# A change to a kernel

A Trainium2 kernel in raw Bass. Each change is traced through the code before it is run; then its result is given, and at the end why.

## The inputs

From the reference program:

~~~python
D_MODEL = 1024
BATCH = 1
SEQ = 256
DEPTH = 2
GRID_W = 64
RET_HEADS = 4
RET_DK = 128
RET_DV = 256
NA_HEADS = 16
NA_DH = 64
NA_WIN_ROWS = 8
NA_WIN_COLS = 16
ML_HEADS = 4
ML_DK = 128
ML_DV = 256
ML_CONV_W = 5
CHUNK = 128
D_FF = -(-8 * D_MODEL // (3 * 256)) * 256
ROPE_BASE = 10000.0
EPS = 1e-6
N_BRANCH = 3
RET_QK = RET_HEADS * RET_DK
RET_V = RET_HEADS * RET_DV
NA_W = NA_HEADS * NA_DH
ML_QK = ML_HEADS * ML_DK
ML_V = ML_HEADS * ML_DV
IN_SPLITS = (RET_QK, RET_QK, RET_V, RET_V, NA_W, NA_W, NA_W, ML_QK, ML_QK, ML_V, ML_V, 4 * ML_HEADS, N_BRANCH * D_MODEL)
IN_W = sum(IN_SPLITS)
kernel_name = "hybrid_retention_natten_mlstm_encoder"
_drawn_inputs = setup_inputs
def setup_inputs(seed: int = 0) -> dict:
    key = jax.random.key(seed)
    ks = jax.random.split(key, 24)
    f32 = jnp.float32
    def nrm(k, shape, scale):
        return jax.random.normal(k, shape, f32) * scale
    x = nrm(ks[0], (BATCH, SEQ, D_MODEL), 1.0)
    norm1_g = 1.0 + nrm(ks[1], (DEPTH, D_MODEL), 0.02)
    w_in = nrm(ks[2], (DEPTH, D_MODEL, IN_W), D_MODEL ** -0.5)
    gate_b = nrm(ks[3], (DEPTH, N_BRANCH * D_MODEL), 0.02)
    ret_base = jnp.log(2.0 ** (5.0 + jnp.arange(RET_HEADS, dtype=f32)) - 1.0)
    ret_decay_logit = ret_base[None, None, :] + nrm(ks[4], (DEPTH, 2, RET_HEADS), 0.1)
    na_rpb = nrm(ks[5], (DEPTH, NA_HEADS, 2 * NA_WIN_ROWS - 1, 2 * NA_WIN_COLS - 1), 0.02)
    ml_conv_w = nrm(ks[6], (DEPTH, ML_CONV_W, 2 * ML_QK), ML_CONV_W ** -0.5)
    ml_conv_b = nrm(ks[7], (DEPTH, 2 * ML_QK), 0.02)
    i_bias = nrm(ks[8], (DEPTH, 2, 1, ML_HEADS), 0.1)
    f_bias = jnp.linspace(3.0, 6.0, ML_HEADS, dtype=f32)[None, None, None, :] + nrm(ks[9], (DEPTH, 2, 1, ML_HEADS), 0.1)
    ml_gate_b = jnp.concatenate([i_bias, f_bias], axis=2)
    ml_norm_g = 1.0 + nrm(ks[10], (DEPTH, ML_V), 0.02)
    w_ret_o = nrm(ks[11], (DEPTH, RET_V, D_MODEL), RET_V ** -0.5)
    w_na_o = nrm(ks[12], (DEPTH, NA_W, D_MODEL), NA_W ** -0.5)
    w_ml_o = nrm(ks[13], (DEPTH, ML_V, D_MODEL), ML_V ** -0.5)
    w_out = nrm(ks[14], (DEPTH, D_MODEL, D_MODEL), D_MODEL ** -0.5)
    norm2_g = 1.0 + nrm(ks[15], (DEPTH, D_MODEL), 0.02)
    w_ffn_up = nrm(ks[16], (DEPTH, D_MODEL, 2 * D_FF), D_MODEL ** -0.5)
    w_ffn_down = nrm(ks[17], (DEPTH, D_FF, D_MODEL), D_FF ** -0.5)
    final_g = 1.0 + nrm(ks[18], (D_MODEL,), 0.02)
    return {"x": x, "norm1_g": norm1_g, "w_in": w_in, "gate_b": gate_b, "ret_decay_logit": ret_decay_logit,
            "na_rpb": na_rpb, "ml_conv_w": ml_conv_w, "ml_conv_b": ml_conv_b, "ml_gate_b": ml_gate_b,
            "ml_norm_g": ml_norm_g, "w_ret_o": w_ret_o, "w_na_o": w_na_o, "w_ml_o": w_ml_o, "w_out": w_out,
            "norm2_g": norm2_g, "w_ffn_up": w_ffn_up, "w_ffn_down": w_ffn_down, "final_g": final_g}
def setup_inputs(seed=0):
    import zlib
    import numpy as np
    out = dict(_drawn_inputs(seed))
    spreads = {}
    factors = {'gate_b': 8.0,
     'na_rpb': 35.311,
     'ml_conv_b': 7.303,
     'ml_norm_g': 6.225,
     'norm2_g': 2.674,
     'final_g': 8.469}
    for name, (base, spread) in spreads.items():
        noise = np.random.default_rng([zlib.crc32(name.encode()), seed]).standard_normal(out[name].shape)
        drawn = base * np.exp(spread * noise) if base else spread * noise
        out[name] = __import__('jax').numpy.asarray(drawn.astype(out[name].dtype))
    for name, factor in factors.items():
        out[name] = (out[name] * factor).astype(out[name].dtype)
    return out
~~~

## The kernel

This version passes the check below. Parts that the changes do not touch are left out, as marked.

~~~python
from contextlib import ExitStack
import numpy as np
import concourse.bass as bass
from concourse import mybir
F32 = mybir.dt.float32
F32R = mybir.dt.float32r
ALU = mybir.AluOpType
ACT = mybir.ActivationFunctionType
AX_X = mybir.AxisListType.X
P = 128
T = 256
NT = T // P
D = 1024
KD = D // P
DEPTH = 2
GRID_W = 64
ROWS = T // GRID_W
WIN_ROWS, WIN_COLS = 8, 16
RET_HEADS, NA_HEADS, ML_HEADS = 4, 16, 4
DK, DV, NA_DH = 128, 256, 64
CONV_W = 5
FF = 2816
EPS = 1e-6
# ... lines 24 to 26 left out
RQ, RK, RV, RG, NQ, NK, NV, MQ, MK, MV, MO, MGATE, MIX = np.cumsum(
    [0, 512, 512, 1024, 1024, 1024, 1024, 1024, 512, 512, 1024, 1024, 16]).tolist()
N512 = 512
UK = 2
# ... lines 31 to 36 stand in the diff
             + [("mix", MIX + j * N512) for j in range(6)]
             + [("mo", MO), ("mo", MO + N512), ("rg", RG), ("rg", RG + N512)])
# ... lines 39 to 43 left out
GROUPS = G_OUT + 2
GATE_OF = {"ret": 0, "na": 1, "ml": 2}
N_UP = FF // 256
UNITS = [("w", g, i) for g in range(GROUPS) for i in range(UPG)]
for c in range(N_UP + 1):
    UNITS += [("up", c, i) for i in range(UPG) if c < N_UP] + [("down", c - 1, i) for i in range(2) if c]
AT = {unit: v for v, unit in enumerate(UNITS)}
# ... lines 51 to 58 left out
def mixer_schedule():
    after = {}
    def put(slot, *step):
# ... lines 62 to 67 stand in the diff
        after.setdefault(2 * (S_NA + h) + 2, []).append(("na_exp", h))
    for h in range(NA_HEADS):
# ... lines 70 to 81 left out
    for half in range(2):
        put(2 * G_PROJ + 1, "turn", "ml", half)
        put(2 * G_PROJ + 4, "turn", "ret", half)
    for name, g, v in (("merged", G_OUT, AT[("w", G_OUT, 0)]), ("norm2", GROUPS, AT[("up", 0, 0)])):
# ... lines 86 to 92 stand in the diff
    return after
MIXER = mixer_schedule()
def up_banks(c):
    return (0, 1) if c % 2 == 0 else (2, 3)
def bank_uses():
# ... lines 98 to 102 left out
    def turn(name, half):
        for b in (2 * half, 2 * half + 1):
            use(b, "turn", name, b)
# ... lines 106 to 138 left out
USES = bank_uses()
N_COLS = 72
COL_NORM1, COL_NORM2, COL_ML, COL_CONV_W, COL_CONV_B = 0, 8, 16, 24, 64
COLUMN = {"norm1": COL_NORM1, "norm2": COL_NORM2, "ml": COL_ML}
BUFFER = {"norm1": 0, "na": 1, "ml": 0, "ret": 1, "merged": 0, "norm2": 1}
def trunk(nc, x_in, norm1_g, w_in, gate_b, ret_decay_logit, na_bias, ml_conv_w, ml_conv_b, ml_gate_b,
# ... lines 145 to 147 left out
    with ctx:
        def sb(name, shape, dtype=F32):
            return ctx.enter_context(nc.sbuf_tensor(name, shape, dtype))
        names = []
        def sem(name):
            s = ctx.enter_context(nc.semaphore(name))
            names.append((name, s))
            return s
        raw = sb("raw", [P, RAW, UK, N512])
# ... lines 157 to 163 left out
        gate_hi = sb("gate_hi", [P, KD, 16], F32R)
        gate_lo = sb("gate_lo", [P, KD, 16], F32R)
        tok = sb("tok", [P, NT, D])
# ... lines 167 to 173 left out
        rv = sb("rv", [P, NT, D])
        small = sb("small", [P, 2048])
        wide = sb("wide", [P, NT, N512])
        ident = sb("ident", [P, P])
        cos = sb("cos", [P, NT, DK])
        sin = sb("sin", [P, NT, DK])
        window = sb("window", [P, GRID_W])
        spread = sb("spread", [16, 2, 64])
        cols_all = sb("cols_all", [P, DEPTH * N_COLS])
        cols = sb("cols", [P, N_COLS])
# ... lines 184 to 193 stand in the diff
        mixg = region_a[:, 0:6144].rearrange("p (n c) -> p n c", n=NT)
        bias = region_b[:, 0:6144].rearrange("p (h j c) -> p h j c", h=NA_HEADS, j=6)
# ... lines 196 to 198 left out
        wide_flat = wide[:, :, :].rearrange("p s c -> p (s c)")
# ... lines 200 to 210 left out
        rows = small[0:N_COLS, 0:DEPTH * P].rearrange("p (l c) -> p l c", l=DEPTH)
        gw = tok[0:64, :, :].rearrange("p n c -> p (n c)").rearrange("p (s t) -> p s t", s=8)
# ... lines 213 to 219 stand in the diff
        rden = stat[:, 16:20].rearrange("p (d n) -> p d n", d=2)
        bn = stat[:, 20:68].rearrange("p (g s) -> p g s", g=8)
        mean_var = stat[:, 68:84].rearrange("p (g s) -> p g s", g=8)
        rs8 = stat[:, 84:92]
        lg = stat[:, 100:108]
        half_rstd, half_rstd2 = stat[:, 108:110], stat[:, 110:112]
# ... lines 226 to 245 stand in the diff
        bias_ok = sem("bias_ok")
# ... lines 247 to 276 stand in the diff
            wait_unit(eng, last_of(g))
        def wait_group_read(eng, g):
            eng.wait_ge(acc_read[g % 2], g // 2 + 1)
        def wait_filled(eng, *name):
            bank, _, n = USES[name]
            eng.wait_ge(filled[bank], n)
        def wait_read(eng, *name):
            bank, n, _ = USES[name]
            eng.wait_ge(read[bank], n)
        def pair(g):
# ... lines 287 to 294 stand in the diff
            def __init__(self, eng, semaphore):
                self.eng, self.semaphore, self.n = eng, semaphore, 0
            def link(self, ins):
                self.n += 1
                ins.then_inc(self.semaphore, 1)
# ... lines 300 to 306 stand in the diff
                if kind == "down":
                    r = (2 * g + i) * P
                    return [w_ffn_down[one, r:r + P, :].rearrange("a p (k c) -> p (a k) c", k=2)]
                if kind == "up":
                    return [w_ffn_up[one, rows_, s:s + 256].rearrange("a (k p) c -> p (a k) c", p=P)
                            for s in (g * 256, FF + g * 256)]
                if g < G_PROJ:
                    w, col = w_in, IN_GROUPS[g][1]
                elif g < G_OUT:
                    w = {"na": w_na_o, "ml": w_ml_o, "ret": w_ret_o}[BRANCHES[(g - G_PROJ) // 2]]
                    col = g % 2 * N512
# ... lines 318 to 339 stand in the diff
            sp.wait_ge(out_sem, 16 * NT)
        def unit_in_count(v):
            return sum(32 if UNITS[w][0] == "up" else 16 for w in range(v % RAW, v + 1, RAW))
        @block.tensor
        def _(pe):
            def begin(*name):
                bank, n, _ = USES[name]
                if n > 1:
                    pe.wait_ge(read[bank], n - 1)
                return bank
            def turn(name, src, half):
                for b in (2 * half, 2 * half + 1):
                    begin("turn", name, b)
                    if name == "merged":
                        pe.wait_ge(branch_sum, 5 + half)
                    if name == "norm2":
                        pe.wait_ge(x_ok, 1 + half)
                    if name == "ml":
                        pe.wait_ge(y_ok, 1 + half)
                    for j in range(2):
                        for n in range(NT):
                            c = (2 * b + j) * P
                            ins = pe.transpose(mix[:, b, j * T + n * P:j * T + (n + 1) * P],
                                               src[:, n, c:c + P], ident[:])
                    ins.then_inc(filled[b], 1)
# ... lines 365 to 368 left out
            def mixer(step):
                what, h = step[0], step[1] if len(step) > 1 else None
                if what == "gate":
                    b = begin("gate")
                    pe.wait_ge(gate_lo_ok, 1)
                    for k in range(KD):
                        ins = products(mix[0:16, b, 0:T], gate_hi[:, k, :], gate_lo[:, k, :],
                                       turned_hi[:, 0, k, :], turned_lo[:, 0, k, :], k == 0, k == KD - 1)
# ... lines 377 to 382 stand in the diff
                                        start=True, stop=True)
                    ins.then_inc(filled[b], 1)
# ... lines 385 to 482 left out
                elif what == "up_turn":
# ... lines 484 to 489 left out
                    ins.then_inc(filled[b], 1)
            def left_of(g):
# ... lines 492 to 508 stand in the diff
                    hi, lo = w_hi[:, slot, :, :], w_lo[:, slot, :, :]
                    if kind == "w":
# ... lines 511 to 545 left out
                    else:
# ... lines 547 to 550 left out
                        for n in range(NT):
                            c = slice(n * P, (n + 1) * P)
                            for j in range(2):
# ... lines 554 to 563 stand in the diff
            split_to = [0]
            def split(end):
                while split_to[0] < min(end, len(UNITS)):
                    v = split_to[0]
                    act.wait_ge(unit_in[v % RAW], unit_in_count(v))
# ... lines 569 to 574 stand in the diff
                    wait_filled(act, "turn", name, b)
                    src = mix[:, b, :].rearrange("p (k t) -> p k t", k=2)
                    if name == "rot":
                        act.activation(rot_T[:, 2 * b:2 * b + 2, :], src, ACT.Copy).then_inc(read[b], 1)
                        continue
                    dst = turned_hi[:, BUFFER[name], 2 * b:2 * b + 2, :]
                    if name in COLUMN:
                        if b == 0 and name == "norm1":
                            act.wait_ge(cols_ok, 1)
                        for j in range(2):
                            c = COLUMN[name] + 2 * b + j
                            ins = act.activation(dst[:, j, :], src[:, j, :], ACT.Copy, scale=cols[:, c:c + 1])
# ... lines 587 to 598 stand in the diff
                if part in ("nq", "nk"):
                    dst = (nqT if part == "nq" else nkT)[:, 4 * (g % 2):4 * (g % 2) + 4, :]
                    wait_group(act, g)
                    act.activation(dst, pair_fm(g), ACT.Copy).then_inc(acc_read[g % 2], 1)
# ... lines 603 to 631 left out
                elif part == "mix":
                    j = g - G_MIX
                    wait_group_read(act, g)
                    if j + 2 < 6:
                        act.dma_start(gate_row[:, j % 2, :], gate_b[bass.ds(layer[0], 1), (j + 2) * N512:
                                      (j + 3) * N512].to_broadcast([P, N512])).then_inc(gate_row_in[j % 2], 16)
                    part = mixg[:, :, j * N512:(j + 1) * N512]
                    act.activation(part, part, ACT.Tanh, scale=0.5).then_inc(mix_th, 1)
            def mixer(step):
                what, h = step[0], step[1] if len(step) > 1 else None
                if what == "gate":
# ... lines 643 to 651 stand in the diff
                    b = USES[("gate_turn",)][0]
                    act.activation(acol[:], mix[:, b, 0:2 * 64].rearrange("p (n r) -> p n r", n=NT), ACT.Copy)
                    act.activation(emt[:], mix[:, b, 2 * 64:4 * 64].rearrange("p (n r) -> p n r", n=NT),
                                   ACT.Exp, scale=-1.0).then_inc(read[b], 1)
                elif what == "na_exp":
                    act.wait_ge(na_soft, h + 1)
                    for n in range(NT):
                        ins = act.activation(na_p[:, h % 2, n, :], na_p[:, h % 2, n, :], ACT.Exp,
                                             bias=na_max[:, h % 2, n:n + 1], accum_out=na_sum[:, h % 2, n:n + 1])
# ... lines 661 to 671 left out
                elif what == "ml_scores":
# ... lines 673 to 678 left out
                    for d, j, t0, t1 in ((0, 0, 0, T), (0, 1, P, T), (1, 0, 0, P), (1, 1, 0, T)):
                        r = 32 * d + h
                        ins = act.activation(ml_e[:, d, j, t0:t1], mix[:, b, d * T + t0:d * T + t1], ACT.Exp,
                                             bias=acol[:, j, r:r + 1])
                    ins.then_inc(read[b], 1)
                elif what == "ret_values":
                    wait_filled(act, "ret_values", h)
                    b = USES[("ret_values", h)][0]
                    act.activation(o_ret[:, :, h * DV:(h + 1) * DV], mix[:, b, :].rearrange(
                        "p (n c) -> p n c", n=NT), ACT.Copy).then_inc(read[b], 1)
# ... lines 689 to 695 stand in the diff
                    if h >= 2:
# ... lines 697 to 735 stand in the diff
                turned_banks("norm1", 0)
                turned_banks("norm1", 1)
                for v, (kind, g, i) in enumerate(UNITS):
                    split(v + 3)
                    slot = (v - 1) // 2 if v % 2 else None
                    if v == 3:
                        act.dma_start(region_b[:], na_bias[bass.ds(l, 1)].rearrange("a p c -> (a p) c")
                                      ).then_inc(bias_in, 16)
                        for s in range(2):
                            act.dma_start(gate_row[:, s, :], gate_b[bass.ds(l, 1), s * N512:(s + 1) * N512
                                          ].to_broadcast([P, N512])).then_inc(gate_row_in[s], 16)
# ... lines 747 to 765 left out
                    if slot == 26:
                        act.wait_ge(rot_ok, 4)
                        act.dma_start(wide[:], c_dist).then_inc(dist_in, 16)
                    if slot == 32:
                        act.wait_ge(decay_arg, RET_HEADS)
# ... lines 771 to 797 stand in the diff
                    pool.tensor_tensor(part, part, window[:, :].rearrange("p (a c) -> p a c", a=1).to_broadcast(
                        [P, 24, GRID_W]), ALU.add).then_inc(bias_ok, 1)
                for h in range(ML_HEADS):
                    wait_read(pool, "ml_rows", h)
                    for d, j in ((0, 0), (0, 1), (1, 0), (1, 1)):
                        block_ = ml_e[:, d, j, j * P:(j + 1) * P]
                        s = 1 if d == 0 else -1
                        pool.affine_select(block_, block_, pattern=[[s, P]], compare_op=ALU.is_ge, fill=0.0,
                                           base=0, channel_multiplier=-s).then_inc(ml_mask, 1)
# ... lines 807 to 822 stand in the diff
            link = steps.link
            split_to, turned = [0], [0]
            def split(end):
                while split_to[0] < min(end, len(UNITS)):
                    v = split_to[0]
                    dve.wait_ge(hi_ok, v + 1)
                    dve.tensor_tensor(w_lo[:, v % SPLIT, :, :], raw[:, v % RAW, :, :],
                                      w_hi[:, v % SPLIT, :, :].bitcast(F32), ALU.subtract).then_inc(lo_ok, 1)
                    split_to[0] += 1
# ... lines 832 to 835 left out
            def turned_banks(name, half):
                for b in (2 * half, 2 * half + 1):
                    src = mix[:, b, :].rearrange("p (k t) -> p k t", k=2)
                    k = slice(2 * b, 2 * b + 2)
                    lo, hi = turned_lo[:, BUFFER[name], k, :], turned_hi[:, BUFFER[name], k, :]
                    if name in COLUMN:
                        c = COLUMN[name] + 2 * b
                        low_part(lo[:, 0, :], src[:, 0, :], cols[:, c:c + 1], hi[:, 0, :])
                        ins = dve.scalar_tensor_tensor(lo[:, 1, :], src[:, 1, :], cols[:, c + 1:c + 2],
                                                       hi[:, 1, :].bitcast(F32), ALU.mult, ALU.subtract)
# ... lines 846 to 866 stand in the diff
                                                ALU.max, ALU.max))
                link(dve.tensor_scalar(g_nm, g_m, -1.0, None, ALU.mult))
                dve.tensor_tensor(g_mt, g_b, g_m, ALU.add).then_inc(g_rows, 1)
            def na_scores(h):
# ... lines 871 to 876 left out
                for n in range(NT):
                    first = 2 * (NT - 1 - n)
# ... lines 879 to 1001 left out
            def project(g):
# ... lines 1003 to 1011 left out
                if i:
                    dve.tensor_tensor(total, total, wide[:], ALU.add).then_inc(branch_sum, 1)
                    dve.wait_ge(branch_sum, g - G_PROJ + 1)
                else:
                    dve.sem_inc(branch_sum, 1)
# ... lines 1017 to 1023 stand in the diff
                    na_probabilities(i)
                elif what == "na_values" and i % 2:
                    p = i // 2
                    b = USES[("na_values", p)][0]
                    low_part(turned_lo[:, 1, p, :], mix[:, b, 0:T], 1.0, turned_hi[:, 1, p, :]).then_inc(read[b], 1)
# ... lines 1029 to 1032 left out
                elif what == "ret_scores":
# ... lines 1034 to 1040 left out
                    dve.sem_inc(read[b], 1)
                elif what == "turn" and i != "rot":
                    turned_banks(i, step[2])
                elif what == "up_turn":
# ... lines 1045 to 1070 stand in the diff
                split(2)
                turned_banks("norm1", 0)
                turned_banks("norm1", 1)
                for v, (kind, g, i) in enumerate(UNITS):
                    split(v + 3)
                    slot = (v - 1) // 2 if v % 2 else -1
                    if kind == "w" and i == UPG - 1:
                        if g < G_PROJ:
# ... lines 1079 to 1081 left out
                        else:
                            wait_group(dve, g)
                            part = x[:, :, (g % 2) * N512:(g % 2 + 1) * N512]
# ... lines 1085 to 1126 left out
                        head_norm(1, o_ret)
                    if v == last_of(G_RG + 1):
# ... lines 1129 to 1145 stand in the diff
    inv_freq = np.float32(10000.0) ** (-np.arange(half, dtype=np.float32) / half)
    angle = np.arange(T, dtype=np.float32)[:, None] * inv_freq.astype(np.float32)[None, :]
    cos = np.tile(np.cos(angle), (1, 2)).astype(np.float32)
    sin = np.tile(np.sin(angle), (1, 2)).astype(np.float32)
# ... lines 1150 to 1153 left out
    first = np.clip(col - WIN_COLS // 2, 0, GRID_W - WIN_COLS)
    inside = (col[None, :] >= first[:, None]) & (col[None, :] < first[:, None] + WIN_COLS)
    window = np.tile(np.where(inside, 0.0, -1.0e30), (2, 1)).astype(np.float32)
    spread = np.zeros((16, 2, 64), np.float32)
# ... lines 1158 to 1164 left out
    rows = np.arange(1, 7)[None, :] - r[:, None] - 3 + WIN_ROWS - 1
# ... lines 1166 to 1170 left out
def kernel(**inputs):
# ... lines 1172 to 1178 left out
    for name, a in laid_out.items():
        arrays[f"in_{name}"] = a
        args.append(nc.dram_tensor(f"in_{name}", a.shape, mybir.dt.from_np(a.dtype), kind="ExternalInput").ap())
    args.append(nc.dram_tensor("out_0", (1, T, D), F32, kind="ExternalOutput").ap())
# ... lines 1183 to 1185 left out
~~~

## The check

Each version is built for the chip and then run in the instruction-level simulator with its race detector on. The run must end, and the outputs must be finite and agree with the reference within bounds. A version can fail by a data race, a semaphore race, a deadlock, NaN or inf, wrong values, a read of memory that it has not written, or a refusal by the build. The simulator fills memory that was never written with NaN and refuses most reads of bytes that still belong to an earlier tile.

## Change 1, to the kernel above

~~~diff
--- before.py
+++ after.py
@@ -31,6 +31,7 @@
 UPG = KD // UK
 RAW = 4
 SPLIT = 3
+HEAD = 2
 IN_GROUPS = ([("nq", NQ), ("nq", NQ + N512), ("nk", NK), ("nk", NK + N512), ("nv", NV), ("nv", NV + N512),
               ("mq", MQ), ("mk", MK), ("mv", MV), ("mv", MV + N512), ("rq", RQ), ("rk", RK),
               ("rv", RV), ("rv", RV + N512)]
@@ -62,6 +63,9 @@
         after.setdefault(2 * slot + 1, []).append(step)
     put(1, "gate")
     put(3, "gate_rows")
+    after.setdefault(8, []).append(("gate_logs",))
+    put(4, "gate_sums")
+    put(5, "gate_maxima")
     put(7, "gate_turn")
     for h in range(NA_HEADS):
         put(S_NA + h, "na_scores", h)
@@ -86,7 +90,7 @@
         after.setdefault(last_of(g - 2) + 2, []).append(("turn", name, 0))
         after.setdefault(v, []).append(("turn", name, 1))
     for c in range(N_UP):
-        v = AT[("up", c + 1, 0)] if c < N_UP - 1 else AT[("down", c - 1, 1)]
+        v = AT[("up", c + 1, 0)] if c < N_UP - 1 else AT[("down", c - 1, 0)]
         after.setdefault(v, []).append(("up_turn", c))
     for v in after:
         after[v].sort(key=lambda s: s[0] in ("na_scores", "ml_scores", "ret_scores"))
@@ -184,10 +188,10 @@
         gate_w_all = sb("gate_w_all", [P, DEPTH * KD * 16])
         gbias_all = sb("gbias_all", [64, DEPTH * 2])
         gbias = sb("gbias", [64, 2])
-        lg_all = sb("lg_all", [P, DEPTH * 8])
+        lg_logits = sb("lg_logits", [P, DEPTH * 8])
         acol = sb("acol", [P, NT, 64])
         emt = sb("emt", [P, NT, 64])
-        stat = sb("stat", [P, 112])
+        stat = sb("stat", [P, 116])
         nqT = region_a[:, 0:2048].rearrange("p (k t) -> p k t", k=8)
         nkT = region_a[:, 2048:4096].rearrange("p (k t) -> p k t", k=8)
         nv = region_a[:, 4096:6144].rearrange("p (n c) -> p n c", n=NT)
@@ -213,7 +217,8 @@
         g_i, g_f, g_e, g_l, g_b, g_a, g_m, g_mt = (gw[:, i, :] for i in range(8))
         g_nm, g_one, g_raw = g_e, g_m, g_mt[0:16, :]
         ss, rstd = stat[:, 0:2], stat[:, 2:4]
-        lg_raw, lg_e, lg_l = (small[:, 1024 + 16 * i:1040 + 16 * i] for i in range(3))
+        lg_e, lg_l = emt[:, 0, 0:8], emt[:, 0, 8:16]
+        ms = stat[:, 112:116].rearrange("p (n b) -> p n b", n=NT)
         na_max = stat[:, 4:8].rearrange("p (s n) -> p s n", s=2)
         na_sum = stat[:, 8:12].rearrange("p (s n) -> p s n", s=2)
         den = stat[:, 12:16].rearrange("p (d n) -> p d n", d=2)
@@ -226,20 +231,10 @@
         half = stat[:, 92:100]
         acc = ctx.enter_context(nc.psum_tensor("acc", [P, 4, N512], F32))
         mix = ctx.enter_context(nc.psum_tensor("mix", [P, 4, N512], F32))
-        unit_in = [sem(f"unit_in{i}") for i in range(RAW)]
-        hi_ok, lo_ok = sem("hi_ok"), sem("lo_ok")
-        unit_used = sem("unit_used")
         acc_read = [sem("acc_read0"), sem("acc_read1")]
-        filled = [sem(f"filled{b}") for b in range(4)]
-        read = [sem(f"read{b}") for b in range(4)]
-        turn_hi = sem("turn_hi")
         bias_in, dist_in = sem("bias_in"), sem("dist_in")
         gate_row_in = [sem("gate_row_in0"), sem("gate_row_in1")]
         cols_ok = sem("cols_ok")
-        sumsq = sem("sumsq")
-        rstd_ok = sem("rstd_ok")
-        half_rstd_ok = sem("half_rstd_ok")
-        xs_ok = sem("xs_ok")
         gate_hi_ok, gate_lo_ok = sem("gate_hi_ok"), sem("gate_lo_ok")
         decay_arg, decay_ok = sem("decay_arg"), sem("decay_ok")
         g_abs, g_ln, g_rows = sem("g_abs"), sem("g_ln"), sem("g_rows")
@@ -247,30 +242,48 @@
         na_soft = sem("na_soft")
         na_exp = sem("na_exp")
         na_prob = sem("na_prob")
+        pad_ok = sem("pad_ok")
         conv_tap, conv_th, conv_silu = sem("conv_tap"), sem("conv_th"), sem("conv_silu")
         rot_ok = sem("rot_ok")
-        ml_exp, ml_mask, ml_wt = sem("ml_exp"), sem("ml_mask"), sem("ml_wt")
+        ml_mask, ml_wt = sem("ml_mask"), sem("ml_wt")
         bn_ok = sem("bn_ok")
         rs_ok = sem("rs_ok")
         y_ok = sem("y_ok")
         ret_wt = sem("ret_wt")
-        mo_th, rg_th = sem("mo_th"), sem("rg_th")
-        mix_th = sem("mix_th")
+        rg_th, mix_th = sem("rg_th"), sem("mix_th")
         branch_sum = sem("branch_sum")
+        mixer_sems = list(names)
+        unit_in = [sem(f"unit_in{i}") for i in range(RAW)]
+        hi_ok, lo_ok = sem("hi_ok"), sem("lo_ok")
+        unit_used = sem("unit_used")
+        filled = [sem(f"filled{b}") for b in range(4)]
+        read = [sem(f"read{b}") for b in range(4)]
+        turn_hi = sem("turn_hi")
+        sumsq = sem("sumsq")
+        half_rstd_ok = sem("half_rstd_ok")
         x_ok = sem("x_ok")
         up_tanh, up_v_ok = sem("up_tanh"), sem("up_v_ok")
         dve_step, act_step, pool_step = sem("dve_step"), sem("act_step"), sem("pool_step")
-        pad_ok = sem("pad_ok")
         arrived = sem("arrived")
-        layer_sems = list(names)
-        consts_in, params_in, x_in_sem, out_sem = sem("consts_in"), sem("params_in"), sem("x_in"), sem("out_sem")
+        layer_sems = [s for s in names[len(mixer_sems):] if s[1] not in unit_in[:HEAD]]
+        slot_reset = sem("slot_reset")
+        bank_done = sem("bank_done")
+        x_next = sem("x_next")
+        next_sq = sem("next_sq")
+        next_step = sem("next_step")
+        next_rstd = sem("next_rstd")
+        xs_ok = sem("xs_ok")
+        x_landed = [sem("x_landed0"), sem("x_landed1")]
+        rows_in, params_in, consts_in = sem("rows_in"), sem("params_in"), sem("consts_in")
+        out_sem = sem("out_sem")
         fixed_ok = sem("fixed_ok")
-        pre_turn, pre_cols, pre_abs, pre_ln, pre_lg = (
-            sem("pre_turn"), sem("pre_cols"), sem("pre_abs"), sem("pre_ln"), sem("pre_lg"))
-        fin_sq, fin_rs, fin_step, fin_y = sem("fin_sq"), sem("fin_rs"), sem("fin_step"), sem("fin_y")
+        pre_turn, pre_cols = sem("pre_turn"), sem("pre_cols")
+        fin_y = sem("fin_y")
         final_g_in = sem("final_g_in")
         go = {e: sem(f"go_{e}") for e in ("act", "dve", "pe", "pool")}
         block = ctx.enter_context(nc.Block())
+        def last_in_slot(v):
+            return max(w for w in range(len(UNITS)) if w % RAW == v % RAW)
         def wait_unit(eng, v):
             eng.wait_ge(unit_used, v + 1)
         def wait_group(eng, g):
@@ -287,8 +300,9 @@
             return acc[:, 2 * (g % 2):2 * (g % 2) + 2, :]
         def pair_fm(g):
             return pair(g).rearrange("p b (k t) -> p (b k) t", t=T)
-        def layer_end(eng, key):
+        def arrive(eng):
             eng.drain().then_inc(arrived, 1)
+        def next_layer(eng, key):
             eng.wait_ge(go[key], 1)
             eng.sem_clear(go[key])
         class Steps:
@@ -300,7 +314,15 @@
                 self.eng.wait_ge(self.semaphore, self.n)
         @block.sync
         def _(sp):
-            sp.dma_start(x[:], x_in.rearrange("b (n p) c -> p (b n) c", p=P)).then_inc(x_in_sem, 16)
+            for n in range(NT):
+                sp.dma_start(x[:, n, :], x_in[0, n * P:(n + 1) * P, :]).then_inc(x_landed[n], 16)
+            sp.dma_start(ident[:], c_ident).then_inc(rows_in, 16)
+            for i, src in enumerate((norm1_g, norm2_g, ml_norm_g)):
+                sp.dma_start(rows[8 * i:8 * i + 8, :, :], src.rearrange("l (k c) -> k l c", c=P)).then_inc(rows_in, 16)
+            sp.dma_start(rows[COL_CONV_W:COL_CONV_B, :, :], ml_conv_w.rearrange("l w (k c) -> (w k) l c", c=P)
+                          ).then_inc(rows_in, 16)
+            sp.dma_start(rows[COL_CONV_B:N_COLS, :, :], ml_conv_b.rearrange("l (k c) -> k l c", c=P)
+                          ).then_inc(rows_in, 16)
             def source(l, v):
                 kind, g, i = UNITS[v]
                 one, rows_ = bass.ds(l, 1), slice(i * UK * P, (i + 1) * UK * P)
@@ -318,22 +340,35 @@
                 else:
                     w, col = w_out, g % 2 * N512
                 return [w[one, rows_, col:col + N512].rearrange("a (k p) c -> p (a k) c", p=P)]
+            def load(l, v):
+                parts = source(l, v)
+                width = N512 // len(parts)
+                for i, src in enumerate(parts):
+                    sp.dma_start(raw[:, v % RAW, :, width * i:width * (i + 1)], src).then_inc(unit_in[v % RAW], 16)
+            for v in range(HEAD):
+                load(0, v)
             with sp.Fori(0, DEPTH) as l:
-                for v in range(len(UNITS)):
-                    slot = v % RAW
+                for v in range(HEAD, len(UNITS)):
                     if v >= RAW:
                         sp.wait_ge(lo_ok, v - RAW + 1)
-                    parts = source(l, v)
-                    width = N512 // len(parts)
-                    for i, src in enumerate(parts):
-                        sp.dma_start(raw[:, slot, :, width * i:width * (i + 1)], src).then_inc(unit_in[slot], 16)
+                    load(l, v)
+                    if v == AT[("up", 5, 0)]:
+                        for _, s in mixer_sems:
+                            sp.sem_clear(s)
+                for v in range(HEAD):
+                    sp.wait_ge(slot_reset, v + 1)
+                    sp.wait_ge(lo_ok, last_in_slot(v) + 1)
+                    load((l + 1) % DEPTH, v)
+                sp.sem_clear(slot_reset)
                 sp.wait_ge(arrived, 4)
                 for _, s in layer_sems:
                     sp.sem_clear(s)
                 for e in go.values():
                     sp.sem_inc(e, 1)
-            sp.dma_start(raw[:, 0, :, :], final_g.partition_broadcast(P).rearrange(
+            sp.dma_start(raw[:, RAW - 1, :, :], final_g.partition_broadcast(P).rearrange(
                 "p (k c) -> p k c", k=2)).then_inc(final_g_in, 16)
+            for v in range(HEAD):
+                sp.wait_ge(unit_in[v], 16)
             for n in range(NT):
                 sp.wait_ge(fin_y, n + 1)
                 sp.dma_start(out[0, n * P:(n + 1) * P, :], tok[:, n, :]).then_inc(out_sem, 16)
@@ -377,6 +412,7 @@
                     ins.then_inc(filled[b], 1)
                 elif what == "gate_rows":
                     wait_read(pe, "gate")
+                    pe.wait_ge(consts_in, 16 * 4)
                     b = begin("gate_rows")
                     for i in range(2):
                         ins = pe.matmul(mix[0:64, b, i * T:(i + 1) * T], spread[:, i, :], g_raw,
@@ -492,17 +528,25 @@
                 if g < G_PROJ:
                     return "norm1"
                 return BRANCHES[(g - G_PROJ) // 2] if g < G_OUT else "merged"
-            pe.wait_ge(consts_in, 16 * 5)
-            pe.wait_ge(params_in, 16 * 17)
+            pe.wait_ge(rows_in, 16 * 6)
             for l in range(DEPTH):
                 ins = pe.transpose(mix[:, 0, l * N_COLS:(l + 1) * N_COLS], rows[:, l, :],
                                    ident[0:N_COLS, 0:N_COLS])
             ins.then_inc(pre_turn, 1)
             pe.wait_ge(pre_cols, 1)
             with pe.Fori(0, DEPTH):
-                pe.wait_ge(xs_ok, 2)
-                turn("norm1", tok, 0)
-                turn("norm1", tok, 1)
+                for b in range(4):
+                    begin("turn", "norm1", b)
+                for n in range(NT):
+                    pe.wait_ge(xs_ok, n + 1)
+                    for b in range(4):
+                        for j in range(2):
+                            c = (2 * b + j) * P
+                            ins = pe.transpose(mix[:, b, j * T + n * P:j * T + (n + 1) * P],
+                                               tok[:, n, c:c + P], ident[:])
+                        if n == NT - 1:
+                            ins.then_inc(filled[b], 1)
+                pe.sem_clear(xs_ok)
                 for v, (kind, g, i) in enumerate(UNITS):
                     slot = v % SPLIT
                     pe.wait_ge(lo_ok, v + 1)
@@ -554,10 +598,14 @@
                                 ins = products(acc[:, 2 * n + j, :], up_hi[:, g % 2, i, c], up_lo[:, g % 2, i, c],
                                                hi[:, j, :], lo[:, j, :], (g, i) == (0, 0),
                                                (g, i) == (N_UP - 1, 1))
-                    ins.then_inc(unit_used, 1)
+                                if v == len(UNITS) - 1:
+                                    ins.then_inc(bank_done, 1)
+                    if v < len(UNITS) - 1:
+                        ins.then_inc(unit_used, 1)
                     for step in MIXER.get(v, []):
                         mixer(step)
-                layer_end(pe, "pe")
+                arrive(pe)
+                next_layer(pe, "pe")
         @block.scalar
         def _(act):
             steps = Steps(act, act_step)
@@ -569,6 +617,9 @@
                     if v >= SPLIT:
                         wait_unit(act, v - SPLIT)
                     act.activation(w_hi[:, v % SPLIT, :, :], raw[:, v % RAW, :, :], ACT.Copy).then_inc(hi_ok, 1)
+                    if v in [last_in_slot(w) for w in range(HEAD)]:
+                        act.sem_clear(unit_in[v % RAW])
+                        act.sem_inc(slot_reset, 1)
                     split_to[0] += 1
             def turned_banks(name, half):
                 for b in (2 * half, 2 * half + 1):
@@ -587,12 +638,24 @@
                     else:
                         ins = act.activation(dst, src, ACT.Copy, scale=0.5 if name == "merged" else 1.0)
                     ins.then_inc(turn_hi, 1)
-            def squares(x_count):
+            def squares():
+                act.wait_ge(x_ok, 2)
                 for n in range(NT):
-                    if x_count:
-                        act.wait_ge(x_ok, x_count)
-                    junk = (wide_flat, small[:, 0:D])[n]
+                    junk = wide_flat if n == 0 else rv[:, 0, :]
                     act.activation(junk, x[:, n, :], ACT.Square, accum_out=ss[:, n:n + 1]).then_inc(sumsq, 1)
+            def next_squares(first):
+                for n in range(NT):
+                    for b in range(2):
+                        c = slice(b * N512, (b + 1) * N512)
+                        if first:
+                            act.wait_ge(x_landed[n], 16)
+                        else:
+                            act.wait_ge(x_next, 2 * n + b + 1)
+                        junk = wide[:, b, :] if n == 0 else rv[:, 0, c]
+                        act.activation(junk, x[:, n, c], ACT.Square, scale=D ** -0.5,
+                                       accum_out=ms[:, n, b:b + 1]).then_inc(next_sq, 1)
+                if not first:
+                    act.sem_clear(x_next)
             def group(g):
                 part = IN_GROUPS[g][0]
                 half_of = slice((g % 2) * N512, (g % 2 + 1) * N512)
@@ -643,9 +706,11 @@
                     wait_filled(act, "gate")
                     b = USES[("gate",)][0]
                     act.activation(g_raw, mix[0:16, b, 0:T], ACT.Copy).then_inc(read[b], 1)
-                elif what == "gate_rows":
-                    act.wait_ge(g_abs, 1)
-                    steps.link(act.activation(g_e, g_e, ACT.Exp, scale=-1.0))
+                elif what == "gate_logs":
+                    act.wait_ge(g_abs, 2)
+                    act.activation(g_e, g_e, ACT.Exp, scale=-1.0)
+                    steps.link(act.activation(lg_e, lg_e, ACT.Exp, scale=-1.0))
+                    act.activation(lg_l, lg_e, ACT.Ln, bias=1.0)
                     act.activation(g_l, g_e, ACT.Ln, bias=1.0).then_inc(g_ln, 1)
                 elif what == "gate_turn":
                     wait_filled(act, "gate_turn")
@@ -689,7 +754,7 @@
                 elif what == "turn":
                     turned_banks(h, step[2])
                     if (h, step[2]) == ("norm2", 1):
-                        squares(2)
+                        squares()
                 elif what == "up_turn":
                     wait_filled(act, "up_turn", h)
                     b = USES[("up_turn", h)][0]
@@ -697,39 +762,24 @@
                         wait_unit(act, AT[("down", h - 2, 1)])
                     act.activation(up_hi[:, h % 2, :, :], mix[:, b, :].rearrange("p (k t) -> p k t", k=2),
                                    ACT.Copy).then_inc(turn_hi, 1)
-            act.dma_start(ident[:], c_ident).then_inc(consts_in, 16)
-            for i, src in enumerate((norm1_g, norm2_g, ml_norm_g)):
-                for l in range(DEPTH):
-                    act.dma_start(rows[8 * i:8 * i + 8, l, :], src[l].rearrange("(k c) -> k c", c=P)
-                                  ).then_inc(params_in, 16)
-            for l in range(DEPTH):
-                act.dma_start(rows[COL_CONV_W:COL_CONV_B, l, :], ml_conv_w[l].rearrange("w (k c) -> (w k) c", c=P)
-                              ).then_inc(params_in, 16)
-                act.dma_start(rows[COL_CONV_B:N_COLS, l, :], ml_conv_b[l].rearrange("(k c) -> k c", c=P)
-                              ).then_inc(params_in, 16)
-            act.dma_start(lg_raw, ret_decay_logit.rearrange("l d h -> (l d h)").partition_broadcast(P)
-                          ).then_inc(params_in, 16)
             act.wait_ge(fixed_ok, 4)
+            next_squares(True)
             for l in range(DEPTH):
                 act.dma_start(gate_w_all[:, l * KD * 16:(l + 1) * KD * 16].rearrange("p (k c) -> p k c", k=KD),
                               w_in[l, :, MGATE:MGATE + 16].rearrange("(k p) c -> p k c", p=P)).then_inc(params_in, 16)
                 for d in range(2):
                     act.dma_start(gbias_all[32 * d:32 * d + 4, 2 * l:2 * l + 2], ml_gate_b[l, d].rearrange(
                         "i h -> h i"), allow_slow_non_contiguous=True).then_inc(params_in, 16)
+            act.dma_start(lg_logits[:], ret_decay_logit.rearrange("l d h -> (l d h)").partition_broadcast(P)
+                          ).then_inc(params_in, 16)
+            act.dma_start(spread[:], c_spread).then_inc(consts_in, 16)
+            act.dma_start(window[:], c_window).then_inc(consts_in, 16)
             act.dma_start(cos[:], c_cos.rearrange("(n p) d -> p n d", p=P)).then_inc(consts_in, 16)
             act.dma_start(sin[:], c_sin.rearrange("(n p) d -> p n d", p=P)).then_inc(consts_in, 16)
-            act.dma_start(window[:], c_window).then_inc(consts_in, 16)
-            act.dma_start(spread[:], c_spread).then_inc(consts_in, 16)
-            act.wait_ge(x_in_sem, 16)
-            act.wait_ge(pre_abs, 1)
-            act.activation(lg_e, lg_e, ACT.Exp, scale=-1.0).then_inc(pre_ln, 1)
-            act.wait_ge(pre_ln, 1)
-            act.activation(lg_l, lg_e, ACT.Ln, bias=1.0).then_inc(pre_ln, 1)
-            act.wait_ge(pre_turn, 1)
             layer = [None]
             with act.Fori(0, DEPTH) as l:
                 layer[0] = l
-                squares(0)
+                act.wait_ge(params_in, 16 * 7)
                 act.activation(gate_hi[:], gate_w_all[:, bass.ds(l * (KD * 16), KD * 16)].rearrange(
                     "p (k c) -> p k c", k=KD), ACT.Copy).then_inc(gate_hi_ok, 1)
                 split(2)
@@ -771,27 +821,35 @@
                         act.activation(decay, decay, ACT.Exp).then_inc(decay_ok, 1)
                     for step in MIXER.get(v, []):
                         mixer(step)
-                layer_end(act, "act")
-            for n in range(NT):
-                act.activation(small[:, n * D:(n + 1) * D], x[:, n, :], ACT.Square,
-                               accum_out=ss[:, n:n + 1]).then_inc(fin_sq, 1)
+                arrive(act)
+                next_squares(False)
+                next_layer(act, "act")
         @block.gpsimd
         def _(pool):
             steps = Steps(pool, pool_step)
             def rsqrt(dst, src, scale):
                 steps.link(pool.tensor_scalar(dst, src, scale, EPS, ALU.mult, ALU.add))
                 return pool.tensor_tensor(dst, dst, half[:, 0:dst.shape[-1]], ALU.pow)
-            pool.memset(half, -0.5).then_inc(fixed_ok, 1)
+            def next_rsqrt():
+                for n in range(NT):
+                    pool.wait_ge(next_sq, 2 * n + 2)
+                    pool.scalar_tensor_tensor(rstd[:, n:n + 1], ms[:, n, 0:1], EPS, ms[:, n, 1:2],
+                                              ALU.add, ALU.add).then_inc(next_step, 1)
+                    pool.wait_ge(next_step, n + 1)
+                    pool.tensor_tensor(rstd[:, n:n + 1], rstd[:, n:n + 1], half[:, 0:1], ALU.pow).then_inc(next_rstd, 1)
+                pool.sem_clear(next_sq)
+                pool.sem_clear(next_step)
             pool.memset(gbias_all[:], 0.0).then_inc(fixed_ok, 1)
             pool.memset(mv[:, :, :, DV:DV + 1], 1.0).then_inc(fixed_ok, 1)
-            pool.memset(stat[:, 0:4], 0.0).then_inc(fixed_ok, 1)
+            pool.memset(ss, 0.0)
+            pool.memset(stat[:, 112:116], 0.0).then_inc(fixed_ok, 1)
+            pool.memset(half, -0.5).then_inc(fixed_ok, 1)
             pool.wait_ge(fixed_ok, 4)
-            pool.wait_ge(consts_in, 16 * 5)
+            next_rsqrt()
             with pool.Fori(0, DEPTH):
                 for c in (0, 2 + T):
                     pool.memset(conv_in[:, :, c:c + 2], 0.0).then_inc(pad_ok, 1)
-                pool.wait_ge(sumsq, 2)
-                rsqrt(rstd, ss, 1.0 / D).then_inc(rstd_ok, 1)
+                pool.wait_ge(consts_in, 16 * 4)
                 pool.wait_ge(bias_in, 16)
                 for i in range(4):
                     part = region_b[:, i * 1536:(i + 1) * 1536].rearrange("p (j c) -> p j c", c=GRID_W)
@@ -807,16 +865,14 @@
                 for i in range(2):
                     pool.wait_ge(bn_ok, i + 1)
                     rsqrt(rs8, mean_var[:, :, 1], 1.0).then_inc(rs_ok, 1)
-                pool.wait_ge(sumsq, 4)
+                pool.wait_ge(sumsq, 2)
                 steps.link(rsqrt(rstd, ss, 1.0 / D))
                 pool.tensor_scalar(half_rstd, rstd, 0.5, None, ALU.mult).then_inc(half_rstd_ok, 1)
                 pool.wait_ge(half_rstd_ok, 1)
                 pool.tensor_tensor(half_rstd2, half_rstd, rstd, ALU.mult).then_inc(half_rstd_ok, 1)
-                layer_end(pool, "pool")
-            pool.wait_ge(fin_sq, 2)
-            pool.tensor_scalar(rstd, ss, 1.0 / D, EPS, ALU.mult, ALU.add).then_inc(fin_step, 1)
-            pool.wait_ge(fin_step, 1)
-            pool.tensor_tensor(rstd, rstd, half[:, 0:NT], ALU.pow).then_inc(fin_rs, 1)
+                arrive(pool)
+                next_rsqrt()
+                next_layer(pool, "pool")
         @block.vector
         def _(dve):
             steps = Steps(dve, dve_step)
@@ -846,21 +902,26 @@
                     else:
                         ins = low_part(lo, src, 0.5 if name == "merged" else 1.0, hi)
                     ins.then_inc(read[b], 1)
-            def scale_x():
-                dve.wait_ge(rstd_ok, 1)
+            def normalise():
                 for n in range(NT):
+                    dve.wait_ge(next_rstd, n + 1)
                     dve.tensor_scalar(tok[:, n, :], x[:, n, :], rstd[:, n:n + 1], None, ALU.mult).then_inc(xs_ok, 1)
-            def gates():
+                dve.sem_clear(next_rstd)
+            def gate_rows():
                 b = USES[("gate_rows",)][0]
                 wait_filled(dve, "gate_rows")
                 link(dve.tensor_scalar(g_f, mix[0:64, b, T:2 * T], gbias[:, 1:2], None, ALU.add))
                 dve.tensor_scalar(g_i, mix[0:64, b, 0:T], gbias[:, 0:1], None, ALU.add).then_inc(read[b], 1)
                 dve.scalar_tensor_tensor(g_e, g_f, -1.0, g_f, ALU.mult, ALU.max).then_inc(g_abs, 1)
-                link(dve.memset(g_one, 1.0))
+                dve.scalar_tensor_tensor(lg_e, lg, -1.0, lg, ALU.mult, ALU.max).then_inc(g_abs, 1)
+                dve.memset(g_one, 1.0)
+            def gate_sums():
                 dve.wait_ge(g_ln, 1)
                 link(dve.scalar_tensor_tensor(g_f, g_f, 0.0, g_l, ALU.min, ALU.subtract))
+                dve.scalar_tensor_tensor(lg, lg, 0.0, lg_l, ALU.min, ALU.subtract)
                 for r, way in ((slice(0, 32), 1), (slice(32, 64), -1)):
                     link(dve.tensor_tensor_scan(g_b[r, ::way], g_f[r, ::way], g_one[r, :], 0.0, ALU.add, ALU.mult))
+            def gate_maxima():
                 link(dve.tensor_tensor(g_a, g_i, g_b, ALU.subtract))
                 for r, way in ((slice(0, 32), 1), (slice(32, 64), -1)):
                     link(dve.tensor_tensor_scan(g_m[r, ::way], g_a[r, ::way], g_a[r, ::way], LOWEST,
@@ -1017,7 +1078,11 @@
             def mixer(step):
                 what, i = step[0], step[1] if len(step) > 1 else None
                 if what == "gate_rows":
-                    gates()
+                    gate_rows()
+                elif what == "gate_sums":
+                    gate_sums()
+                elif what == "gate_maxima":
+                    gate_maxima()
                 elif what == "na_scores":
                     na_scores(i)
                 elif what == "na_prob":
@@ -1045,26 +1110,21 @@
                     b = USES[("up_turn", i)][0]
                     low_part(up_lo[:, i % 2, :, :], mix[:, b, :].rearrange("p (k t) -> p k t", k=2), 1.0,
                              up_hi[:, i % 2, :, :]).then_inc(read[b], 1)
-            dve.wait_ge(params_in, 16 * 17)
             dve.wait_ge(fixed_ok, 4)
-            dve.scalar_tensor_tensor(lg_e, lg_raw, -1.0, lg_raw, ALU.mult, ALU.max).then_inc(pre_abs, 1)
             dve.wait_ge(pre_turn, 1)
             dve.tensor_copy(cols_all[:], mix[:, 0, 0:DEPTH * N_COLS]).then_inc(pre_cols, 1)
             dve.wait_ge(pre_cols, 1)
             for l in range(DEPTH):
                 part = cols_all[:, l * N_COLS + COL_ML:l * N_COLS + COL_ML + 8]
                 dve.tensor_scalar(part, part, 0.5, None, ALU.mult).then_inc(pre_cols, 1)
-            dve.wait_ge(pre_ln, 2)
-            dve.scalar_tensor_tensor(lg_all[:], lg_raw, 0.0, lg_l, ALU.min, ALU.subtract).then_inc(pre_lg, 1)
-            dve.wait_ge(pre_lg, 1)
             dve.wait_ge(pre_cols, 3)
-            dve.wait_ge(consts_in, 16 * 5)
-            dve.wait_ge(x_in_sem, 16)
+            normalise()
             with dve.Fori(0, DEPTH) as l:
                 dve.tensor_copy(cols[:], cols_all[:, bass.ds(l * N_COLS, N_COLS)]).then_inc(cols_ok, 1)
+                dve.wait_ge(params_in, 16 * 7)
+                dve.wait_ge(consts_in, 16 * 4)
                 dve.tensor_copy(gbias[:], gbias_all[:, bass.ds(l * 2, 2)])
-                link(dve.tensor_copy(lg, lg_all[:, bass.ds(l * 8, 8)]))
-                scale_x()
+                link(dve.tensor_copy(lg, lg_logits[:, bass.ds(l * 8, 8)]))
                 dve.wait_ge(gate_hi_ok, 1)
                 dve.tensor_tensor(gate_lo[:], gate_w_all[:, bass.ds(l * (KD * 16), KD * 16)].rearrange(
                     "p (k c) -> p k c", k=KD), gate_hi[:].bitcast(F32), ALU.subtract).then_inc(gate_lo_ok, 1)
@@ -1129,17 +1189,20 @@
                         wait_group_read(dve, G_RG)
                         wait_group_read(dve, G_RG + 1)
                         dve.scalar_tensor_tensor(o_ret, o_ret, 0.5, rgs, ALU.mult, ALU.mult).then_inc(y_ok, 1)
-                wait_unit(dve, len(UNITS) - 1)
+                arrive(dve)
                 for n in range(NT):
-                    part = x[:, n, :].rearrange("p (b c) -> p b c", b=2)
-                    link(dve.tensor_tensor(part, part, acc[:, 2 * n:2 * n + 2, :], ALU.add))
-                layer_end(dve, "dve")
-            dve.wait_ge(fin_rs, 1)
+                    for b in range(2):
+                        dve.wait_ge(bank_done, 2 * n + b + 1)
+                        part = x[:, n, b * N512:(b + 1) * N512]
+                        dve.tensor_tensor(part, part, acc[:, 2 * n + b, :], ALU.add).then_inc(x_next, 1)
+                dve.sem_clear(bank_done)
+                normalise()
+                next_layer(dve, "dve")
+            dve.wait_ge(xs_ok, 2)
             dve.wait_ge(final_g_in, 16)
             for n in range(NT):
-                dve.scalar_tensor_tensor(tok[:, n, :], x[:, n, :], rstd[:, n:n + 1],
-                                         raw[:, 0, :, :].rearrange("p k c -> p (k c)"), ALU.mult,
-                                         ALU.mult).then_inc(fin_y, 1)
+                dve.tensor_tensor(tok[:, n, :], tok[:, n, :], raw[:, RAW - 1, :, :].rearrange("p k c -> p (k c)"),
+                                  ALU.mult).then_inc(fin_y, 1)
 def shape_constants():
     ident = np.eye(P, dtype=np.float32)
     half = DK // 2
~~~

### Trace

1. Hunks in order.
- `HEAD = 2`. Gate steps split over v=7, 8, 9 and 11. The last `up_turn` moves one unit earlier.
- `lg_logits` replaces `lg_all`, `stat` grows by four columns, `lg_e`/`lg_l` move into `emt`, and `ms` is new.
- Semaphores are regrouped into `mixer_sems` and `layer_sems`; new ones are `slot_reset`, `bank_done`, `x_next`, `next_*`, `x_landed` and `rows_in`.
- `layer_end` splits into `arrive` and `next_layer`.
- sync: parameter DMAs, head loads, mid-layer clears, next-layer prefetch, `final_g` into slot 3.
- PE: norm1 transposes ordered n outermost, `bank_done` on the last unit.
- ACT: `slot_reset`, `next_squares`, `gate_logs`. Pool: `next_rsqrt`. DVE: `normalise`, split gates, per-bank x update, new final scale.

2. DMA counts. `rows_in`: ident, three norms, conv weights and conv bias give 6, and PE waits 16*6. `params_in`: (1+2)*2+1=7, waited as 16*7. `consts_in`: spread, window, cos, sin give 4, waited as 16*4 by PE before `spread`, by Pool before `window`, and by DVE. The `(w k)` grouping has w stride 1024 = 8*128, so it is one regular partition step over 40 rows, matching 24:64. These totals are all full counts, as the Trainium skill's DMA page requires for landed data.

3. Can slot 0 or 1 be refilled or counted wrongly? The FF part has 44 up and 22 down units, 66 in all, on top of a multiple of 4, so N mod 4 is 2. The last unit in slot 0 is N-2 and in slot 1 is N-1. ACT waits the full `unit_in_count`, splits, clears, then increments `slot_reset`: 1 for slot 0, 2 for slot 1. Sync waits `slot_reset` 1 and `lo_ok` N-1, then 2 and N. The low split also follows `hi_ok`, so both readers of `raw` are done. The DMA restarts from zero and leaves 16, which unit 0 waits for in the next layer. `layer_sems` excludes `unit_in[:HEAD]`, so the later clear leaves the count alone. Slots 2 and 3 are cleared at the barrier and loaded after it. On the last trip `(l + 1) % DEPTH` is 0, within bounds; the spare loads are awaited, and `final_g` uses slot 3.

4. Do the clears of `mixer_sems` at v=AT(up,5,0) meet live waits? Sync has waited `lo_ok` v-3. DVE split v-4, so it is at iteration v-6 or later, up(4,0). ACT split the same unit after `unit_used` v-6, so PE has finished v-7 = down(2,1). Every projection, NA, ML and retention step is earlier. Pool's last mixer wait is `bn_ok`; its norm2 scale follows, and the up work consumes that scale in left-out lines. `acc_read` is in the group; its FF guard, left out, belongs to the first down unit, which wrote `acc` long before. `x_ok`, `half_rstd_ok` and `up_tanh` are not in the group. Next increments, such as `cols_ok` and `pad_ok`, follow `go`. No printed wait crosses the clear.

5. Last unit. PE increments `bank_done` after each (n,j), order banks 0,1,2,3; DVE waits 2n+b+1 and reads bank 2n+b. The page on PSUM makes different banks safe together, and PE never returns to a finished bank in that unit. The last `unit_used` increment disappears together with `wait_unit(dve, len(UNITS) - 1)`; ACT's split waits reach only N-4.

6. Is early `arrive` on DVE unsafe? After it DVE touches only `bank_done`, `x_next`, `next_rstd` and `xs_ok`, none in `layer_sems`, and calls no `link`. ACT touches `x_next` and `next_sq`; Pool touches `next_sq`, `next_step` and `next_rstd`. PE arrives only after a drain, so clearing `unit_used`, `filled` and `read` follows its work.

7. Clears of the new semaphores. DVE clears `bank_done` after 4; PE adds again only after the next layer's work. ACT clears `x_next` after reading 4. Pool clears `next_sq` after 4, before its mask work, on which the next layer's final chain depends. `next_rstd` is cleared after 2. PE clears `xs_ok` after 2 at layer start; DVE adds again only after PE's `bank_done`. On the last layer nobody clears it, and DVE's closing wait for 2 holds.

8. Norm values. `next_squares` uses scale D^-0.5, so each half gives half a mean square; Pool forms (ms0+EPS)+ms1, then pow -0.5. That equals the former rstd. Junk goes to `wide` and `rv[:,0,:]`, after `x_next` at the layer end. A next-layer write cannot overtake it: DVE needs `next_rstd`, which follows all four squares, and PE needs `xs_ok`. At the start `x_landed` precedes the read of x, and all four `fixed_ok` increments come before the squares; `half` is among them. `squares()` keeps full sums, and `sumsq` now reaches exactly 2.

9. Norm1 transposes: n=0 fills columns j*256..+128 of all banks, n=1 the rest, and `filled[b]` rises only at n=1. Bank 0's preamble contents are read before `pre_cols`, awaited by PE. `tok` for the next layer is rewritten after bank 3 finished, so all PE reads of it are over.

10. Gates. DVE at v=7 writes g_e and lg_e, giving `g_abs` 2. ACT at v=8 exponentiates both; the link after the second covers both before the logs. `g_ln` is on the last log, so DVE at v=9 sees lg_l and g_l. `g_one` is written unlinked, but the link on g_f is later on DVE and covers it; lg's update is likewise before the linked scans. `emt` is overwritten by ACT only at v=15, after `g_rows` passes through PE. ACT at v=8 needs `unit_used` 8, which PE gives before its v=7 mixer step, so no cycle forms.

11. Last `up_turn` at down(9,0): `up_hi[0]` was last read by down(8,1), which ACT waits for, while down 9 uses half 1. PE has already signalled down(9,0). The position of the up(10) activation code is left out; earlier groups use up(c+1,0), and nothing printed makes a cycle.

12. The riskiest new access is next-layer prefetch into raw slots 0 and 1 with ACT clearing their counters, closed by `sp.wait_ge(slot_reset, v + 1)` and `sp.wait_ge(lo_ok, last_in_slot(v) + 1)`. Remaining doubts are the left-out FF lines and Pool's `scalar_tensor_tensor`, whose legality the Trainium skill does not say. The forecast is a pass.

Verdict before the run: it passes the check (chance of passing: 80 in 100).

### Result

The version was refused by the build.

~~~text
ValueError: I-6089: Engine Pool is invalid for TensorScalarPtr instruction. Must be DVE. A scalar_tensor_tensor runs only on the Vector engine (DVE), and the compiler refuses the program. Use nc.vector.scalar_tensor_tensor
  line 1246, in kernel: trunk(nc, *args)
  line 827, in trunk: @block.gpsimd
  line 848, in _: next_rsqrt()
  line 836, in next_rsqrt: pool.scalar_tensor_tensor(rstd[:, n:n + 1], ms[:, n, 0:1], EPS, ms[:, n, 1:2],
~~~

## Trying a fix

The message refuses the instruction at line 836, reached from `next_rsqrt()` at line 848 in the `@block.gpsimd` body: `pool.scalar_tensor_tensor(rstd[:, n:n + 1], ms[:, n, 0:1], EPS, ms[:, n, 1:2],` is built only for the Vector engine. Change 1 added that call; step 12 of the trace only doubted it. No other printed Pool line makes such a call. A repair can form `(ms0 + EPS) + ms1` from forms Pool already uses, `tensor_scalar` and `tensor_tensor`. The second instruction reads what the first wrote, so `next_step` must reach 2n+1 before the sum and 2n+2 before the power. Keeping both on Pool leaves the `next_sq` and `next_rstd` handshakes unchanged, while moving the call to the Vector engine would need another handshake around the Pool power.

~~~diff
--- before.py
+++ after.py
@@ -834,7 +834,8 @@
                 for n in range(NT):
                     pool.wait_ge(next_sq, 2 * n + 2)
-                    pool.scalar_tensor_tensor(rstd[:, n:n + 1], ms[:, n, 0:1], EPS, ms[:, n, 1:2],
-                                              ALU.add, ALU.add).then_inc(next_step, 1)
-                    pool.wait_ge(next_step, n + 1)
+                    pool.tensor_scalar(rstd[:, n:n + 1], ms[:, n, 0:1], EPS, None, ALU.add).then_inc(next_step, 1)
+                    pool.wait_ge(next_step, 2 * n + 1)
+                    pool.tensor_tensor(rstd[:, n:n + 1], rstd[:, n:n + 1], ms[:, n, 1:2], ALU.add).then_inc(next_step, 1)
+                    pool.wait_ge(next_step, 2 * n + 2)
                     pool.tensor_tensor(rstd[:, n:n + 1], rstd[:, n:n + 1], half[:, 0:1], ALU.pow).then_inc(next_rstd, 1)
                 pool.sem_clear(next_sq)
~~~

Pool now receives only instruction kinds that it already builds, and the value keeps the same order of additions. `next_step` reaches 1, 2, 3 and 4, each count waited for before the next use, and Pool clears it after the wait for 4, so every trip starts from zero. No space is added. The remaining risk is a second fault hidden by the build refusal, most likely in the mid-layer clears or in the left-out feed-forward lines. Chance of passing: 77 in 100.

The patched version passed the check.

The run confirms that the Pool `scalar_tensor_tensor` was the fault and that no second fault was hidden behind it for the check; the patched version was not run on a chip. The patch cures the fault and keeps `(ms0 + EPS) + ms1`. It gives up the single instruction for that sum: each `n` takes one more Pool instruction and one more wait, which the added read of `rstd` needs.

## Why change 1 failed

The build's message gives the rule without a condition on operand sizes, values or semaphore counts: a `scalar_tensor_tensor` runs only on the Vector engine, and the compiler refuses the program otherwise. Before the change Pool formed the reciprocal root for norm1 through `rsqrt` from one full sum of squares per token, which needs only a `tensor_scalar` and a power by `tensor_tensor`. Splitting the sum into two halves brought in the second tensor input.

On a chip. The build refuses this version, so no program exists and nothing reaches a chip.

The trace in hindsight. Step 8 is where the fault was passed over. It worked out what "(ms0+EPS)+ms1" evaluates to and did not ask whether Pool may issue the instruction. Step 12 then named exactly this instruction as a remaining doubt and forecast a pass anyway, ranking the raw-slot prefetch as the riskiest access. An open question of legality should have weighed more.

The printed code gave a warning. Pool's other printed compute calls are `memset`, `tensor_scalar`, `tensor_tensor` and `affine_select`, while every other printed `scalar_tensor_tensor` is issued by `dve`. The call was thus the first of its kind on that engine among the printed lines. That pattern alone is no proof, but it made the match of instruction and engine the deciding question.

The counts in steps 1, 2, 3, 4 and 10 hold: 6, 7 and 4 DMAs, 66 feed-forward units, the clear point seven units after down(2,1), and the gate steps at 7, 8, 9, 11 and 15.

To carry over. When a change issues an instruction kind on an engine that did not issue it before, settle its legality there before its arithmetic. A `scalar_tensor_tensor` on Pool is refused by the build, whereas a `tensor_scalar` followed, after a wait, by a `tensor_tensor` passed in this kernel.
